# A change to a kernel

A Trainium2 kernel in raw Bass. Each change is traced through the code before it is run; then its result is given, and at the end why.

## The inputs

From the reference program:

~~~python
D_MODEL = 2048
BATCH = 1
SEQ = 512
DEPTH = 1
DEC_BATCH = 8
DEC_SEQ = 1
PAST_LEN = 2048
PAGE_SIZE = 128
N_HEADS = 16
N_KV_HEADS = 2
HEAD_DIM = 64
GROUP = N_HEADS // N_KV_HEADS
ATTN_WIDTH = N_HEADS * HEAD_DIM
KV_WIDTH = N_KV_HEADS * HEAD_DIM
WINDOW = 128
BLOCK = WINDOW
ROPE_THETA = 10000.0
CONV_WIDTH = D_MODEL // 2
CONV_K = 3
D_FF = 5632
PLE_DIM = 256
RMS_EPS = 1e-6
IN_COLS = ATTN_WIDTH + 2 * KV_WIDTH + 3 * CONV_WIDTH + 2 * D_MODEL
kernel_name = "hybrid_swa_sink_shortconv_convffn_step"
_drawn_inputs = setup_inputs
def setup_inputs(seed: int = 0) -> dict:
    key = jax.random.key(seed)
    ks = jax.random.split(key, 26)
    f32 = jnp.float32
    def nrm(k, shape, scale=1.0):
        return jax.random.normal(k, shape, f32) * scale
    def gain(k):
        return 1.0 + 0.05 * jax.random.normal(k, (DEPTH, D_MODEL), f32)
    return {
        "x_prompt": nrm(ks[0], (BATCH, SEQ, D_MODEL)),
        "x_sample": nrm(ks[1], (DEC_BATCH, DEC_SEQ, D_MODEL)),
        "state_attn_k": nrm(ks[2], (DEPTH, DEC_BATCH, WINDOW, N_KV_HEADS, HEAD_DIM)),
        "state_attn_v": nrm(ks[3], (DEPTH, DEC_BATCH, WINDOW, N_KV_HEADS, HEAD_DIM)),
        "state_conv": nrm(ks[4], (DEPTH, DEC_BATCH, CONV_K - 1, CONV_WIDTH)),
        "state_ffn_conv": nrm(ks[5], (DEPTH, DEC_BATCH, CONV_K - 1, D_FF)),
        "p_prompt": nrm(ks[6], (DEPTH, BATCH, SEQ, PLE_DIM)),
        "p_sample": nrm(ks[7], (DEPTH, DEC_BATCH, DEC_SEQ, PLE_DIM)),
        "norm_mix_pre": gain(ks[8]),
        "norm_mix_post": gain(ks[9]),
        "norm_ffn_pre": gain(ks[10]),
        "norm_ffn_post": gain(ks[11]),
        "w_in": nrm(ks[12], (DEPTH, D_MODEL, IN_COLS), D_MODEL ** -0.5),
        "attn_sinks": nrm(ks[13], (DEPTH, N_HEADS), 0.5),
        "conv_w": nrm(ks[14], (DEPTH, CONV_K, CONV_WIDTH), CONV_K ** -0.5),
        "w_attn_branch": nrm(ks[15], (DEPTH, ATTN_WIDTH, D_MODEL), ATTN_WIDTH ** -0.5),
        "w_conv_branch": nrm(ks[16], (DEPTH, CONV_WIDTH, D_MODEL), CONV_WIDTH ** -0.5),
        "b_gate": nrm(ks[17], (DEPTH, 2, D_MODEL), 0.02),
        "w_o": nrm(ks[18], (DEPTH, D_MODEL, D_MODEL), D_MODEL ** -0.5),
        "w_ffn_up": nrm(ks[19], (DEPTH, D_MODEL, 2 * D_FF), D_MODEL ** -0.5),
        "ffn_conv_w": nrm(ks[20], (DEPTH, CONV_K, D_FF), CONV_K ** -0.5),
        "ffn_conv_b": nrm(ks[21], (DEPTH, D_FF), 0.02),
        "w_ffn_down": nrm(ks[22], (DEPTH, D_FF, D_MODEL), D_FF ** -0.5),
        "w_ple": nrm(ks[23], (DEPTH, PLE_DIM, D_MODEL), PLE_DIM ** -0.5),
        "w_ple_gate": nrm(ks[24], (DEPTH, D_MODEL, D_MODEL), D_MODEL ** -0.5),
    }
def setup_inputs(seed=0):
    import zlib
    import numpy as np
    out = dict(_drawn_inputs(seed))
    spreads = {}
    factors = {'attn_sinks': 8.0, 'b_gate': 8.0, 'ffn_conv_b': 5.062}
    for name, (base, spread) in spreads.items():
        noise = np.random.default_rng([zlib.crc32(name.encode()), seed]).standard_normal(out[name].shape)
        drawn = base * np.exp(spread * noise) if base else spread * noise
        out[name] = __import__('jax').numpy.asarray(drawn.astype(out[name].dtype))
    for name, factor in factors.items():
        out[name] = (out[name] * factor).astype(out[name].dtype)
    return out
~~~

## The kernel

This version passes the check below. Parts that the changes do not touch are left out, as marked.

~~~python
from contextlib import ExitStack
import concourse.bass as bass
from concourse import mybir
import numpy as np
P = 128
D = 2048
KD = D // P
TP, TS = 512, 8
T = TP + TS
HALF = T // 2
HD, NH, NKV, GRP = 64, 16, 2, 8
KA = NH * HD // P
FF = 5632
KF = FF // P
PLE = 256
KP = PLE // P
BLK = 128
NB = TP // BLK
EPS = 1e-6
SCALE = HD ** -0.5
KH = 8
U_Q, U_CONV, U_SIG = 2, 6, 18
U_BR = 32
U_AT = U_BR + KD // 2
U_O = U_AT + KD // 2
U_UP = U_O + KD // 2
U_DOWN = U_UP + KF
DOWN_NK = (8, 8, 6)
U_GATE = U_DOWN + 8 * 3
U_END = U_GATE + KD // 2
SETS = ((0, U_BR, 8), (U_O, 8, 8), (U_UP, KF, 8),
        (U_DOWN, 8, 8), (U_DOWN + 8, 8, 8), (U_DOWN + 16, 8, 6), (U_GATE, 8, 8))
NBR = 2 * KD
PLAIN = (0, U_UP, U_GATE)
CONV_H = 14 * U_BR + 7 * (U_AT - U_BR)
BR_H = 14 * U_BR + 7 * (U_O - U_BR)
PLE_H = BR_H + 14 * (U_UP - U_O)
NPH = 8
R_CONV = U_BR + 1
R_O = R_CONV + KD // 2
R_PLE = R_O + KD // 2
NR = R_PLE + 1 + U_END - U_UP
def kind(u):
    return "g" if u < U_Q or u >= U_SIG else "q" if u < U_CONV else "CuB"[(u - U_CONV) % 3]
def gate_of(u):
    return u if u < U_Q else u - U_SIG + U_Q
ATT = {U_CONV + 7: 0, U_CONV + 10: 1, **{U_SIG + n: n + 2 for n in range(14)}}
# ... lines 48 to 53 stand in the diff
def gates_of(u):
    m = 2 * (u - U_BR)
    first = [m - 1] if u > U_BR and u != U_AT else []
    late = [LATE_GATES[u]] if u in LATE_GATES else []
    return first + late + ([m] if u not in (U_AT - 1, U_O) else [])
GATES = [m for u in range(U_BR, U_O + 1) for m in gates_of(u)]
GATE_AT = {m: p for p, m in enumerate(GATES)}
TURN = {u + 1: n for u, n in ATT.items() if u != LAST}
STORING = [u for u in range(U_BR) if kind(u) in "qgB"]
def stores_before(u):
    return sum(w < u and w % 2 == u % 2 for w in STORING)
def h_of(u, j, h=0):
    if u < U_BR:
        return 14 * u + 2 * j + h
    if u < U_O:
        return 14 * U_BR + 7 * (u - U_BR) + j
    return BR_H + 14 * (u - U_O) + 2 * j + h + (NPH if u >= U_UP else 0)
def r_of(u):
    if u < U_BR:
        return u + 1
    if u < U_O:
        return R_CONV + (u - U_BR) // 2
    return R_O + u - U_O + (1 if u >= U_UP else 0)
def unit_of(r):
    if r < R_CONV:
        return r - 1
    if r < R_O:
        return U_BR + 2 * (r - R_CONV) + 1
    return U_O + r - R_O - (1 if r > R_PLE else 0)
C_MIXPRE, C_MIXPOST, C_FFNPRE, C_FFNPOST = 0, KD, 2 * KD, 3 * KD
C_CONVW = 4 * KD
C_BGATE = C_CONVW + 3 * KA
C_FCONVW = C_BGATE + 2 * KD
C_FCONVB = C_FCONVW + 3 * KF
NCHAN = C_FCONVB + KF
def build(nc, sstream, x_in, p_in, chan_in, sinkp_in, sinks_in, cstate_in, fstate_in,
# ... lines 90 to 93 left out
    with ExitStack() as ctx:
# ... lines 95 to 110 left out
        def sub(name, shape, dt=f32):
            t_ = at(name, shape, o[0], dt)
            o[0] += -(-int(np.prod(shape[1:])) // 8) * 32
# ... lines 114 to 146 left out
        kT_sb = sub("kT_sb", [P, BLK + T])
        v_tok = sub("v_tok", [P, NB + 1, P])
# ... lines 149 to 167 left out
        SR = 3 * 32 + GRP
        k_cache = sub("k_cache", [P, TS, BLK])
        v_cache = sub("v_cache", [P, TS, P])
        ss_sb = sub("ss_sb", [SR, TS // 2, BLK])
# ... lines 172 to 178 left out
        q_blk = [sub(f"q_blk{i}", [P, 2, BLK]) for i in range(2)]
        before = sub("before", [P, BLK])
        half_of = sub("half_of", [P, 2, BLK])
        s_sb = sub("s_sb", [P, 4, BLK])
        pT_sb = sub("pT_sb", [P, 2, 4, BLK])
        aw = sub("aw", [P, 2, T])
# ... lines 185 to 225 left out
        SPAN = 87
# ... lines 227 to 247 left out
        pair = [ctx.enter_context(nc.psum_tensor(f"pair{i}", [P, 2, 512], f32)) for i in range(4)]
        bank = [pair[2][:, 0, :], pair[2][:, 1, :], pair[3][:, 0, :], pair[3][:, 1, :]]
        def keys_of(g, j):
            return bank[g].rearrange("p (v j s) -> p v j s", v=2, j=2)[:, :, j, :]
# ... lines 252 to 255 left out
        def both(i):
            return pair[i][:, :, 0:HALF]
# ... lines 258 to 309 left out
        PLE_S = len(SPLIT)
# ... lines 311 to 355 left out
        def halves(s, h):
            kh = SETS[s][2] // 2
            return slice(h * kh, (h + 1) * kh)
# ... lines 359 to 373 left out
        def sem(name):
            return ctx.enter_context(nc.semaphore(name))
# ... lines 376 to 396 left out
        pool_set = sem("pool_set")
# ... lines 398 to 403 left out
        v_stored = sem("v_stored")
# ... lines 405 to 427 left out
        a_rdy = sem("a_rdy")
# ... lines 429 to 491 left out
        def rows_merged(eng, rows):
            eng.wait_ge(merged_ready, rows)
        block = ctx.enter_context(nc.Block())
        @block.sync
        def _(sp):
# ... lines 497 to 513 left out
            def kv_piece(q, a, b, done):
                c = slice(a % KH * P, (a % KH + b - a) * P)
# ... lines 516 to 591 left out
            sp.wait_ge(a_rdy, 16)
# ... lines 593 to 753 left out
        def _(pe):
            def quarter_of(k):
                return s_raw[0][k // KH], s_raw[0][2 + k // KH], slice(k % KH * P, (k % KH + 1) * P)
            def x_half(k, h):
                return raw4[:, 2 * (k // KH) + h, k % KH, :]
            def square_sum():
                pe.wait_ge(sq_added, KD - 1)
                for h in range(2):
                    mm = pe.matmul(pair[1][:, h, 0:HALF], ones[:, :],
                                   sqacc1[:, h * HALF:(h + 1) * HALF], start=True, stop=True)
                mm.then_inc(sum_ready, 1)
            pe.wait_ge(pool_set, 1)
            for n in range(9):
                pe.matmul(pair[0][:, 0, 0:P], ones[:, :], ones[:, :], start=True, stop=True)
            for k in range(KD):
# ... lines 769 to 771 left out
                for n, w in enumerate(quarter_of(k)[:2]):
# ... lines 773 to 776 left out
                    for h in range(2):
                        mm = pe.matmul(pair[2 + n][:, h, 0:HALF], w[:, quarter_of(k)[2]], x_half(k, h),
                                       start=k == 0, stop=k == KD - 1, skip_group_check=True)
                mm.then_inc(kv_used, 1)
            def v_turn():
                pe.wait_ge(scaled, 4)
                for b in range(NB):
                    pe.transpose(bank[2][:, b * P:(b + 1) * P], vT_sb[:, b * P:(b + 1) * P],
                                 ident[:, :])
                pe.transpose(bank[3][0:TS, 0:P], vT_sb[:, TP:T], ident[:, :]).then_inc(v_turned, 1)
            def sample_scores():
                pe.wait_ge(qs_rdy, KA)
                pe.wait_ge(k_placed, 1)
                pe.wait_ge(kc_in, 48)
                for g in range(NKV):
                    for n in range(TS):
                        r = 32 * (2 * g + n % 2)
                        mm = pe.matmul(bank[2 * g][r:r + GRP, (n // 2) * P:(n // 2 + 1) * P],
                                       q_s[HD * g:HD * g + HD, :, n],
                                       k_cache[HD * g:HD * g + HD, n, :], start=True, stop=True)
                    mm.then_inc(sample_pe, 1)
            def sample_turn():
                pe.wait_ge(sample_dve, 3)
                for n in range(TS // 2):
                    mm = pe.transpose(bank[1][:, n * SR:(n + 1) * SR], ss_sb[:, n, :],
                                      ident[0:SR, 0:SR])
                mm.then_inc(sample_pe, 1)
            def sample_values():
                pe.wait_ge(sample_dve, 4)
                for g in range(NKV):
                    for n in range(TS):
                        r = 32 * (2 * g + n % 2)
                        mm = pe.matmul(bank[0][HD * g:HD * g + HD, n * TS:(n + 1) * TS],
                                       v_cache[:, n, HD * g:HD * g + HD], pTs_sb[:, n // 2, r:r + GRP],
                                       start=True, stop=True)
                mm.then_inc(sample_pe, 1)
            def scores(n):
                blk, w = step_of(n)
                pe.wait_ge(q_in[n % 2], 16 * (n // 2 + 1))
                if n == 0:
# ... lines 817 to 829 stand in the diff
                for h in range(4):
                    mm = pe.transpose(bank[3][:, h * BLK:(h + 1) * BLK], s_sb[:, h, :], ident[:, :])
                mm.then_inc(pT_ready, 1)
            def values(n):
                blk = step_of(n)[0]
# ... lines 835 to 846 stand in the diff
                    return {0: v_turn}
                if u == U_CONV + 3:
                    return {0: sample_scores}
                if u == U_CONV + 4:
                    return {0: sample_turn, 3: sample_values}
                here = {}
                if u in TURN or u in ATT:
                    here[-1] = lambda: (scores(ATT[u]) if u in ATT else None,
                                        values(TURN[u]) if u in TURN else None)
                if u in ATT:
                    here[4] = lambda: turn(ATT[u])
                if u == LAST:
                    here[5] = lambda: values(ATT[u])
                return here
            banks = [(0, 0), (0, 1), (1, 0), (1, 1)]
            def bank_of(j, parity):
                a, b = banks[(parity, 3, parity, 2, parity, 3, parity)[j]]
                return pair[a][:, b, 0:HALF]
            def banks_free(s, u, j, parity):
                copies = 1 - earlier(u, s)
                if j == 0 and not (isinstance(u, int) and u < 2):
                    pe.wait_ge(c21_out, u - 1)
                if j == 1 and not (isinstance(u, int) and u == 0):
                    pe.wait_ge(c12_out, u)
                if j == 2:
                    pe.wait_ge(r1_out, u + copies)
                if j == 3 and not (isinstance(u, int) and u == 0):
                    pe.wait_ge(c11_out, u)
                if j == 4:
                    pe.wait_ge(r2_out, u + copies)
                if j == 5:
                    pe.wait_ge(r5_out, u + copies)
                if j == 6:
                    pe.wait_ge(c22_out, u + 1)
                if isinstance(u, int) and u - 1 in PLAIN and j == 3:
# ... lines 882 to 884 left out
            def x_sum(n):
# ... lines 886 to 888 left out
                for h in range(2):
                    mm = pe.matmul(pair[2][:, h, 0:HALF], ones[:, :],
                                   sq_x[n % 7][:, h * HALF:(h + 1) * HALF],
                                   start=n == 0, stop=False, skip_group_check=True)
                mm.then_inc(xsq_summed, 1)
            def rest_of_sum():
                pe.wait_ge(sq_added, KD - 1 + KD - 7)
                for h in range(2):
                    mm = pe.matmul(pair[2][:, h, 0:HALF], ones[:, :],
                                   sq_sum[:, h * HALF:(h + 1) * HALF],
                                   start=False, stop=True, skip_group_check=True)
                mm.then_inc(sum_ready, 1)
            def plain_unit(s, also={}):
# ... lines 902 to 911 left out
                for k in range(nk * 2):
# ... lines 913 to 921 left out
                    for row, n, h in blocks(k):
# ... lines 923 to 927 left out
                        mm = pe.matmul(pair[a][:, b, 0:HALF],
                                       s_raw[r % 2][2 * n + k // KH][:, row % KH * P:(row % KH + 1) * P], src,
                                       start=row == 0, stop=row == nk * 2 - 1, skip_group_check=True)
                    if k >= 2:
                        mm.then_inc(v_used, 1)
                    if k in also:
                        also[k]()
            def split_plain_unit():
                pe.wait_ge(root_rdy, 1)
                for k in range(KD):
# ... lines 938 to 946 left out
                    for (wt, r), (n, h, b) in order:
                        mm = pe.matmul(pair[h][:, b, 0:HALF],
# ... lines 949 to 951 left out
                                       stop=k == KD - 1 and r is x_lo, skip_group_check=True)
                        if k == KD - 1 and r is x_lo and (n, h) == (0, 0):
                            mm.then_inc(v_used, 1)
                    if k >= 3:
                        mm.then_inc(v_used, 1)
            def raw_product(s, u, j, parity):
# ... lines 958 to 963 left out
                for h in range(2):
# ... lines 965 to 981 left out
                    for kk in range(kh):
# ... lines 983 to 985 left out
                        mm = pe.matmul(out, w[:, kk * P:kk * P + P], src[:, k, :],
                                       start=j in (0, 1, 3) and k == 0, stop=k == nk - 1,
                                       skip_group_check=True)
                    mm.then_inc(v_used, 1)
# ... lines 990 to 1002 left out
            def split_product(s, u, j, parity, weights):
# ... lines 1004 to 1008 left out
                for h in range(2):
# ... lines 1010 to 1012 left out
                    for kk in range(kh):
                        k = h * kh + kk
                        for n, (wt, r) in enumerate(((v_hi, hi), (v_hi, lo), (v_lo, hi))):
                            mm = pe.matmul(out, wt[:, slot, kk * P:kk * P + P], r[:, k, :],
                                           start=j in (0, 1, 3) and k == 0 and n == 0,
                                           stop=k == nk - 1 and n == 2,
                                           skip_group_check=True)
                    mm.then_inc(v_used, 1)
# ... lines 1021 to 1038 left out
            def half_sums(phase):
                pe.wait_ge(sq_h_added, added_squares(phase, 31))
                pe.matmul(pair[2][:, 1, 0:HALF], ones[:, :], sq_acc[:, 1, :],
                          start=True, stop=True).then_inc(half_rdy, 1)
                pe.matmul(pair[2][:, 0, 0:HALF], ones[:, :], sq_acc[:, 0, :],
                          start=True, stop=False)
            def last_square(phase):
                pe.wait_ge(sq_h_rdy, 32 * phase + 32)
                pe.matmul(pair[2][:, 0, 0:HALF], ones[:, :], sq_h[:, 1, :],
                          start=False, stop=True).then_inc(half_rdy, 1)
            def token_sums(h, squares, first, last):
                for b, t in enumerate(SPANS):
                    mm = pe.matmul(pair[2][0:SPAN, h, 504 + b:505 + b], squares[:, t:t + SPAN], ones[:, 0:1],
                                   start=first and b == 0, stop=last, skip_group_check=True)
                if last:
                    mm.then_inc(half_rdy, 1)
            def spread(h):
                pe.wait_ge(inverted, 2 - h)
                for b, t in enumerate(SPANS):
                    mm = pe.matmul(pair[2][:, h, t:t + SPAN],
                                   inv[0:SPAN, 3 * h + b:3 * h + b + 1].to_broadcast([SPAN, P]),
                                   spread_id[0:SPAN, 0:SPAN], start=True, stop=True, skip_group_check=True)
                mm.then_inc(half_rdy, 1)
            def ple_tile(t):
# ... lines 1063 to 1075 left out
                for kk in range(KP):
                    w = slice((2 * (t % 2) + kk) * P, (2 * (t % 2) + kk + 1) * P)
                    for n, (wt, r) in enumerate(((v_hi, p_hi), (v_hi, p_lo), (v_lo, p_hi))):
                        for h in range(2):
                            mm = pe.matmul(pair[acc][:, h, 0:HALF], wt[:, (PLE_S + i) % 4, w],
                                           r[:, kk, h * HALF:(h + 1) * HALF],
                                           start=kk == 0 and n == 0, stop=kk == KP - 1 and n == 2)
                mm.then_inc(v_used if t % 2 else ple_done, 1)
# ... lines 1084 to 1087 left out
            def branch_unit(u):
                hi, lo = (cf_hi, cf_lo) if u < U_AT else (af_hi, af_lo)
                for j in range(7):
# ... lines 1091 to 1096 left out
                    for k in range(KC):
                        for i, (wt, r) in enumerate(((v_hi, hi[j]), (v_hi, lo[j]), (v_lo, hi[j]))):
                            mm = pe.matmul(out, wt[:, n % 4, k * P:k * P + P], r[:, k, :],
                                           start=j in (0, 1, 3) and k == 0 and i == 0,
                                           stop=k == KC - 1 and i == 2, skip_group_check=True)
                    mm.then_inc(v_used, 1)
# ... lines 1103 to 1113 left out
            for s in range(2, S_GATE + 1):
                if s == S_GATE:
# ... lines 1116 to 1118 left out
                    for n in range(2):
                        pe.matmul(pair[3][:, 1, 0:HALF], ones[:, :], chan[:, 0:HALF], start=True, stop=True)
# ... lines 1121 to 1124 left out
                    pe.matmul(pair[3][:, 1, 0:HALF], ones[:, :], chan[:, 0:HALF], start=True, stop=True)
# ... lines 1126 to 1128 left out
        def _(act):
            def warm(func, n):
                nc.scalar.activation(table_out[:, n:n + 1], chan[:, 0:1], func)
            def root(n):
                act.wait_ge(sum_ready, n + 1)
                act.wait_ge(pool_set, 2)
                nc.scalar.activation(two(rstd[:, :]), both(2 if n else 1), ACT.Sqrt, scale=1.0 / D,
                                     bias=eps).then_inc(root_rdy, 1)
            def half_root(phase, h):
                if phase == 0:
                    act.wait_ge(half_rdy, 2 - h)
                    nc.scalar.activation(rstd[:, h * HALF:(h + 1) * HALF], pair[2][:, h, 0:HALF], ACT.Sqrt,
# ... lines 1141 to 1143 left out
                nc.scalar.activation(inv[0:SPAN, 3 * h:3 * h + 3], pair[2][0:SPAN, h, 504:507], ACT.Sqrt,
# ... lines 1145 to 1162 left out
            act.wait_ge(pool_set, 1)
# ... lines 1164 to 1221 left out
            def copied(u, j, dst, done):
                act.wait_ge(v_used, h_of(u, j, 1) + 1)
                a, b = ((0, u % 2), (1, 1), (0, u % 2))[j]
                nc.scalar.activation(dst, pair[a][:, b, 0:HALF], ACT.Copy).then_inc(done, 1)
            def fourth(u, dst):
                act.wait_ge(v_used, h_of(u, 6, 1) + 1)
                nc.scalar.activation(dst, pair[0][:, u % 2, 0:HALF], ACT.Copy).then_inc(c21_out, 1)
# ... lines 1229 to 1271 left out
            def plain_unit(s, d11, d12, d22, d21):
# ... lines 1273 to 1283 left out
                for dst, (a, b), done in ((d11, (3, 0) if u else (0, 1), c11_out), (d12, (1, 1), c12_out),
# ... lines 1285 to 1287 left out
                    nc.scalar.activation(dst, pair[a][:, b, 0:HALF], ACT.Copy).then_inc(done, 1)
# ... lines 1289 to 1329 left out
            def y_square(u, m):
# ... lines 1331 to 1336 left out
                if u == U_UP - 1 and m == 3:
                    act.wait_ge(v_used, h_of(u, 6, 1) + 1)
                    src = pair[0][:, u % 2, 0:HALF]
# ... lines 1340 to 1364 left out
                return evac
            def p_high():
                act.wait_ge(p_ready, 16)
                for k in range(KP):
                    nc.scalar.activation(p_hi[:, k, :], p_raw[:, k, :], ACT.Copy).then_inc(p_split_hi, 1)
            def wo_evac(u, i):
                y_evac(True, True)(u, i)
                if u == U_UP - 1 and i == 7:
                    p_high()
            def sigmoid_g(u, n):
                if u == 0:
                    act.wait_ge(scaled, n + 1)
                for e in ((c11_out, c12_out), (c22_out, c21_out))[n]:
                    act.wait_ge(e, u + 1)
                i = gate_of(u)
                act.wait_ge(bias_half, 1)
                nc.scalar.activation(d_h[u % 2][:, n, :], d_h[u % 2][:, n, :], ACT.Tanh, scale=0.5,
                                     bias=chan[:, C_BGATE + KD * n + i:C_BGATE + KD * n + i + 1])\
                  .then_inc(gate_rdy, 1)
            def exponentials(n):
                act.wait_ge(m_ready, n + 1)
                if n:
                    act.wait_ge(pT_ready, n)
                for h in range(4):
                    nc.scalar.activation(s_sb[:, h, :], current(h // 2)[:, h % 2, :], ACT.Exp, scale=SCALE,
                                         bias=small[:, 1, h:h + 1],
                                         accum_out=small[:, 3, h:h + 1])
                nc.scalar.activation(small[:, 4, 0:4], small[:, 2, 0:4], ACT.Exp)\
                  .then_inc(e_ready, 1)
            def attention_out(n):
                blk, w = step_of(n)
                if blk == 0:
                    act.wait_ge(as_rdy, 1)
                    if w:
                        act.wait_ge(af_stored, 32 * w)
                    nc.scalar.activation(aw[:, :, TP:T], as_st[:, 2 * w:2 * w + 2, :], ACT.Copy)
                act.wait_ge(pv_ready, n + 1)
                nc.scalar.activation(aw[:, :, blk * BLK:(blk + 1) * BLK],
                                     bank[2][:, 0:256].rearrange("p (v s) -> p v s", v=2),
                                     ACT.Copy).then_inc(a_rdy, 1)
            def conv_first(m):
                for n in range(2):
                    act.wait_ge(z_rdy, 2 * m + n + 1)
                    if m:
                        act.wait_ge(cf_stored, 16 * m)
                    c = C_CONVW + 2 * KA + 2 * m + n
                    nc.scalar.activation(cv[n][:, 0:TP], d_h[(U_CONV + 3 * m + 1) % 2][:, n, 0:TP],
                                         ACT.Copy, scale=chan[:, c:c + 1]).then_inc(conv_tap, 1)
            def sample_scaled():
                act.wait_ge(sample_pe, 2)
                act.wait_ge(pool_set, 5)
                for r in (64, 96):
                    nc.scalar.activation(ss_sb[r:r + GRP, :, :],
                                         bank[2][r:r + GRP, :].rearrange("p (n s) -> p n s", n=TS // 2),
                                         ACT.Copy, scale=SCALE).then_inc(sample_act, 1)
            def sample_exp():
                act.wait_ge(sample_dve, 2)
                nc.scalar.activation(ss_sb[:, :, :], ss_sb[:, :, :], ACT.Exp).then_inc(sample_act, 1)
                nc.scalar.activation(small[0:SR, 2, 0:4], small[0:SR, 1, 0:4], ACT.Exp)\
                  .then_inc(sample_act, 1)
            def h_evac(u, i):
                d, k = d_h[u % 2], kind(u)
                late = 7 if u == 1 else 0
                if i == 0 and 1 < u < U_CONV + 3:
                    fourth(u - 1, d_h[(u - 1) % 2][:, 1, 0:HALF])
                if u and kind(u - 1) == "g" and i - late in (0, 1):
                    sigmoid_g(u - 1, i - late)
                if i == (0 if is_first(u) else 1):
                    if stores_before(u):
                        act.wait_ge(h_stored[u % 2], 16 * stores_before(u))
                    if k == "B":
                        act.wait_ge(z_rdy, 2 * ((u - U_CONV) // 3) + 2)
                    if U_CONV + 3 <= u <= U_SIG + 1 and kind(u - 2) == "u":
                        act.wait_ge(cv_rdy, 2 * ((u - 2 - U_CONV) // 3) + 1)
                    copied(u, 0, d[:, 0, 0:HALF], r1_out)
                if i == 3:
# ... lines 1441 to 1644 left out
            def last_sigmoids():
# ... lines 1646 to 1651 left out
                nc.scalar.activation(d[:, 1, 0:HALF], pair[0][:, u % 2, 0:HALF], ACT.Sigmoid)\
# ... lines 1653 to 1655 left out
        def _(dve):
# ... lines 1657 to 1705 left out
                dve.tensor_tensor(x_tile(k), x_tile(k), two(rstd[:, :]), ALU.mult).then_inc(h_rdy, 1)
            def states():
                dve.wait_ge(tab_ready, 16 * 7)
                for nb, wcol, state, dst in ((KA, C_CONVW, cst_sb, cs_s), (KF, C_FCONVW, fst_sb, fs_s)):
                    if nb == KF:
                        dve.wait_ge(state_done, 1)
                    for j, o_ in ((0, dst), (1, cst_tmp)):
                        st.done(dve.tensor_tensor(
                            o_[:, 0:nb, :], state[:, :, :, j],
                            chan[:, wcol + nb * j:wcol + nb * (j + 1)].unsqueeze(2)
                            .to_broadcast([P, nb, TS]), ALU.mult))
                    st.wait()
                    dve.tensor_tensor(dst[:, 0:nb, :], dst[:, 0:nb, :], cst_tmp[:, 0:nb, :],
                                      ALU.add).then_inc(state_done, 1)
            def kv_evac(n):
                dve.wait_ge(kv_used, KD)
                dve.tensor_tensor(two((k_in, vT_sb)[n][:, :]), both(2 + n), two(rstd[:, :]), ALU.mult)\
                   .then_inc(scaled, 1)
            def sine(r):
                dve.wait_ge(rope_in[r % 2], 64 * (r // 2 + 1))
                if r == 0:
                    dve.wait_ge(tab_ready, 16 * 7)
                dve.tensor_tensor(rope_s[r % 2][:, :], rope_s[r % 2][:, :], sin[:, :], ALU.mult)\
                   .then_inc(rope_mul, 1)
            def cosine(r):
                src = d_h[(U_Q + r // 2) % 2][:, r % 2, :] if r < KA else k_in[:, :]
                dve.wait_ge(rope_in[r % 2], 64 * (r // 2 + 1))
                dve.tensor_tensor(src, src, cos[:, :], ALU.mult).then_inc(rope_mul, 1)
            def turn_q(r):
                src = d_h[(U_Q + r // 2) % 2][:, r % 2, :] if r < KA else k_in[:, :]
                dst = src if r < KA else kT_sb[:, BLK:BLK + T]
                dve.wait_ge(rope_mul, 2 * r + 2)
                dve.tensor_tensor(dst, src, rope_s[r % 2][:, :], ALU.add).then_inc(rope_done, 1)
            def q_sample(r):
                dve.wait_ge(rope_done, r + 1)
# ... lines 1741 to 1748 stand in the diff
                dve.tensor_copy(k_cache[:, :, 0], kT_sb[:, BLK + TP:BLK + T]).then_inc(k_placed, 1)
            sm = small[0:SR, :, 0:TS // 2]
            def per_row(col):
                return sm[:, col, :].unsqueeze(2).to_broadcast([SR, TS // 2, BLK])
            def sample_max():
                dve.wait_ge(sample_pe, 1)
                dve.wait_ge(pool_set, 5)
                for r in (0, 32):
                    st.done(dve.tensor_scalar(ss_sb[r:r + GRP, :, :],
                                              bank[0][r:r + GRP, :].rearrange("p (n s) -> p n s", n=TS // 2),
                                              SCALE, None, ALU.mult))
                st.wait()
                dve.wait_ge(sample_act, 2)
                st.done(dve.tensor_reduce(sm[:, 0, :], ss_sb[:, :, :], AX.X, ALU.max))
            def sample_shift():
                st.wait()
                st.done(dve.tensor_scalar(sm[:, 0, :], sm[:, 0, :], sinks[0:SR, :], None, ALU.max))
                st.wait()
                dve.tensor_scalar(sm[:, 1, :], sm[:, 0, :], -1.0, sinks[0:SR, :], ALU.mult, ALU.add)\
                   .then_inc(sample_dve, 1)
                dve.tensor_tensor(ss_sb[:, :, :], ss_sb[:, :, :], per_row(0), ALU.subtract)\
                   .then_inc(sample_dve, 1)
            def sample_prob():
                dve.wait_ge(sample_act, 4)
                st.done(dve.tensor_reduce(sm[:, 3, :], ss_sb[:, :, :], AX.X, ALU.add))
                st.wait()
                st.done(dve.tensor_tensor(sm[:, 3, :], sm[:, 3, :], sm[:, 2, :], ALU.add))
                st.wait()
                st.done(dve.reciprocal(sm[:, 4, :], sm[:, 3, :]))
                st.wait()
                dve.tensor_tensor(ss_sb[:, :, :], ss_sb[:, :, :], per_row(4), ALU.mult)\
                   .then_inc(sample_dve, 1)
            def sample_turned():
                dve.wait_ge(sample_pe, 3)
                dve.tensor_copy(pTs_sb[:, :, :],
                                bank[1][:, 0:TS // 2 * SR].rearrange("p (a b) -> p a b", a=TS // 2))\
                   .then_inc(sample_dve, 1)
            def sample_out():
                dve.wait_ge(sample_pe, 4)
                dve.tensor_copy(as_st[:, :, :],
                                bank[0][:, 0:TS * GRP].rearrange("p (n t) -> p t n", n=TS))\
                   .then_inc(as_rdy, 1)
            def wrap(n, g):
# ... lines 1792 to 1794 left out
                here = before[:, :].unsqueeze(1).to_broadcast([P, 2, BLK])
                data = previous(g) if first_key(n) == 0 else here
                dve.copy_predicated(current(g), here.bitcast(mybir.dt.uint32), data).then_inc(wrapped, 1)
            def shifts(n):
                w = step_of(n)[1]
                sk = sinkp[:, 4 * w:4 * w + 4]
                for g in range(NKV):
# ... lines 1802 to 1811 left out
            def probabilities(n):
# ... lines 1813 to 1818 left out
                dve.tensor_tensor(s_sb[:, :, :], s_sb[:, :, :],
                                  small[:, 5, 0:4].unsqueeze(2).to_broadcast([P, 4, BLK]),
                                  ALU.mult).then_inc(prob_ready, 1)
            def turned(n):
# ... lines 1823 to 1825 left out
                for j in range(2):
                    dve.tensor_tensor(pT_sb[:, j, :, :], bank[3].rearrange("p (h s) -> p h s", h=4),
                                      half_of[:, j, :].unsqueeze(1).to_broadcast([P, 4, BLK]),
# ... lines 1829 to 1883 left out
            def attention_form(w, j):
                to = last_forms if w == 3 else cv_forms
                b11, b12, b21, b22 = aw[:, 0, 0:HALF], aw[:, 0, HALF:T], aw[:, 1, 0:HALF], aw[:, 1, HALF:T]
                if j == 1:
                    dve.wait_ge(a_rdy, 4 * w + 4)
# ... lines 1889 to 1999 left out
            def x_bank(u):
                return pair[0][:, u % 2, 0:HALF]
            y_bank, z_bank = pair[1][:, 0, 0:HALF], pair[1][:, 1, 0:HALF]
# ... lines 2003 to 2471 left out
            def last_x():
# ... lines 2473 to 2478 left out
                def half_product(k, h):
                    row = y_sb[:, k, h * HALF:(h + 1) * HALF]
                    return dve.scalar_tensor_tensor(out=row, in0=row, scalar=gain(k),
                                                    in1=pair[2][:, h, 0:HALF], op0=ALU.mult, op1=ALU.mult)
# ... lines 2483 to 2639 left out
            dve.wait_ge(pool_set, 7)
# ... lines 2641 to 2705 left out
        def _(pool):
            pool.memset(ones[:, :], 1.0).then_inc(pool_set, 1)
            pool.memset(eps, EPS).then_inc(pool_set, 1)
            pool.memset(kT_sb[:, 0:BLK], 0.0).then_inc(pool_set, 1)
            pool.memset(v_tok[:, 0, :], 0.0).then_inc(pool_set, 1)
# ... lines 2711 to 2725 left out
            def first_part(u):
                w, h = max(u - 2, U_BR - 1), u % 2
                c = slice(h * 4 * P, (h + 1) * 4 * P)
                pool.wait_ge(v_lo_rdy, s_of(w, 1, h) + 1)
                pool.wait_ge(s2_done, sums_of(w, h))
                pool.dma_start(s_one[:, c], sstream[r_of(u), 2, :, c]).then_inc(s1_pair[h], 16)
            def second_part(u):
                h = u % 2
                c = slice(h * 4 * P, (h + 1) * 4 * P)
                pool.wait_ge(s1_pair[h], 32 * ((u - U_BR) // 2) + 16)
                pool.dma_start(s_one[:, c], sstream[r_of(u), 3, :, c], accum_op=ALU.add).then_inc(s1_pair[h], 16)
            def half_turn(r):
                u = U_Q + r // 2
                if r < KA:
                    for n in ((c11_out, c12_out), (c22_out, c21_out))[r % 2]:
                        pool.wait_ge(n, u + 1)
                    src = d_h[u % 2][:, r % 2, :]
                else:
                    src = k_in
                if r >= 2:
                    pool.wait_ge(rope_done, r - 1)
                for to, of in ((0, 32), (32, 0), (64, 96), (96, 64)):
                    pool.dma_start(rope_s[r % 2][to:to + 32, :], src[of:of + 32, :])\
                        .then_inc(rope_in[r % 2], 16)
            add_first_sum(2)
            for u in range(U_Q, U_CONV):
                add_first_sum(u + 1)
                if u == U_Q:
                    pool.wait_ge(h_rdy, KD)
                    pool.wait_ge(scaled, 4)
                    pool.memset(sq_acc[:, :, :], 0.0).then_inc(sq_h_added, 1)
                    pool.dma_start(vT_out, vT_sb[:, TP - BLK:T]).then_inc(tail_out, 16)
                half_turn(2 * (u - U_Q))
                half_turn(2 * (u - U_Q) + 1)
            add_first_sum(U_CONV + 1)
            half_turn(KA)
            add_first_sum(U_CONV + 2)
            pool.wait_ge(rope_done, KA + 1)
# ... lines 2764 to 2770 stand in the diff
            pool.dma_start(v_cache[0:1, :, :], v_new[:, :]).then_inc(kc_in, 16)
            pool.memset(ss_sb[:, :, :], 0.0).then_inc(pool_set, 1)
            add_first_sum(U_CONV + 4)
            add_first_sum(U_CONV + 5)
            pool.wait_ge(as_rdy, 1)
            def q_load(n):
                blk, w = step_of(n)
                pool.dma_start(q_blk[n % 2][:, :, :],
                               q_scr[:, 2 * w:2 * w + 2, blk * BLK:(blk + 1) * BLK])\
                    .then_inc(q_in[n % 2], 16)
            for i in range(2):
                pool.wait_ge(h_stored[i], 16 * stores_before(U_CONV + i))
            pool.dma_start(before[:, :], mask_in[:, 0, :]).then_inc(mask_ready, 16)
            pool.dma_start(half_of[:, :, :], mask_in[:, 1:3, :]).then_inc(mask_ready, 16)
            q_load(0)
            q_load(1)
            for n in range(16):
                if n + 2 < 16:
                    pool.wait_ge(sc_ready, 2 * n + 2)
                    q_load(n + 2)
                if n == 2:
                    add_first_sum(U_SIG + 1)
                if n == 14:
                    first_part(U_BR)
                    first_part(U_BR + 1)
                    second_part(U_BR)
                    second_part(U_BR + 1)
                if n % 4 == 3:
                    w = n // 4
                    if w == 3:
                        first_part(U_BR + 2)
                        second_part(U_BR + 2)
                        first_part(U_BR + 3)
                        second_part(U_BR + 3)
                    pool.wait_ge(af_rdy, 4 * w + 4)
                    pool.dma_start(af_scr[0:4, :, w, :].rearrange("n p t -> p n t"),
                                   aw.rearrange("p r (h t) -> p (r h) t", h=2)).then_inc(af_stored, 16)
# ... lines 2808 to 2820 left out
            for z in fzb:
                pool.memset(z[:, 0:2], 0.0).then_inc(pool_set, 1)
# ... lines 2823 to 2828 left out
def kernel(**inputs):
    import concourse.bacc as bacc
    from concourse.bass_utils import run_bass_kernel_spmd
    v = {n: np.asarray(a) for n, a in inputs.items()}
    f = np.float32
    pairs = np.concatenate([np.r_[HD * t:HD * t + HD, HD * (t + GRP):HD * (t + GRP) + HD]
                            for t in range(GRP)])
    w_in, up, down = v["w_in"][0], v["w_ffn_up"][0], v["w_ffn_down"][0]
    qw, kvw = w_in[:, 0:NH * HD], w_in[:, NH * HD:NH * HD + 2 * P]
    c0 = NH * HD + 2 * P
    cw = KA * P
    def quads(w1, w2, k1, k2):
        nk, nt = len(k1), w1.shape[1] // P
        out = np.zeros((nt, 4, P, KH * P), f)
        for n, (w, k) in enumerate(((w1, k1), (w1, k2), (w2, k1), (w2, k2))):
            rows = np.concatenate([w[P * b:P * b + P] for b in k])
            out[:, n, :, :nk * P] = (rows.reshape(nk, P, nt, P).transpose(2, 1, 0, 3)
# ... lines 2846 to 2859 left out
    conv = np.stack([pairs_of(w_in[:, c0 + o:c0 + o + cw]) for o in (cw, 2 * cw, 0)], 1)
    sparts = [quads(kvw[:, 0:P], kvw[:, P:2 * P], lower, upper), gates[0:U_Q], pairs_of(qw[:, pairs]),
              conv.reshape(-1, 4, P, KH * P), gates[U_Q:],
              conv_pairs(v["w_conv_branch"][0]), conv_pairs(v["w_attn_branch"][0][pairs]),
              pairs_of(v["w_o"][0]), ple, quads(up[:, :FF], up[:, FF:], lower, upper)]
    for c, nk in enumerate(DOWN_NK):
        sparts.append(quads(tiles(down, 0), tiles(down, 1), range(16 * c, 16 * c + nk),
                            range(16 * c + nk, 16 * c + 2 * nk)))
    sparts.append(pairs_of(v["w_ple_gate"][0]))
    sstream = np.concatenate(sparts)
    def fmajor(a):
        return a.T.reshape(a.shape[1] // P, P, a.shape[0]).transpose(1, 0, 2)
    def cols(a):
        return a.reshape(a.shape[0], -1, P).transpose(2, 0, 1).reshape(P, -1)
    x = fmajor(np.concatenate([v["x_prompt"][0], v["x_sample"][:, 0]]))
    p = fmajor(np.concatenate([v["p_prompt"][0, 0], v["p_sample"][0, :, 0]]))
    chan = np.concatenate([cols(v["norm_mix_pre"]), cols(v["norm_mix_post"]),
                           cols(v["norm_ffn_pre"]), cols(v["norm_ffn_post"]),
                           cols(v["conv_w"][0]), cols(v["b_gate"][0]),
                           cols(v["ffn_conv_w"][0]), cols(v["ffn_conv_b"])], 1)
    sk = v["attn_sinks"][0].reshape(NKV, 4, 2)
    sinkp = np.broadcast_to(sk.transpose(1, 0, 2).reshape(1, NH), (P, NH))
    sinks = np.zeros((P, 1), f)
    for quadrant in range(4):
        g0 = GRP * (quadrant // 2)
        sinks[32 * quadrant:32 * quadrant + GRP, 0] = v["attn_sinks"][0][g0:g0 + GRP]
    def state(a, k):
        return a.reshape(TS, 2, k, P).transpose(3, 2, 0, 1)
    ks = v["state_attn_k"][0].reshape(TS, BLK, P)
    vs = v["state_attn_v"][0].reshape(TS, BLK, P)
    eye = np.eye(P, dtype=f)
    inv = (f(10000.0) ** (-np.arange(HD // 2, dtype=f) / f(HD // 2))).astype(f)
    pos = np.concatenate([np.arange(TP), np.full(TS, 2048)]).astype(f)
    ang = (pos[None, :] * inv[:, None]).astype(f)
# ... lines 2894 to 2900 stand in the diff
        kcache=ks[:, 1:].transpose(2, 0, 1), vcache=vs[:, 1:].transpose(1, 0, 2),
        kstate=ks[:, 1:], vstate=vs[:, 1:],
        cst1=v["state_conv"][0][:, 1], fst1=v["state_ffn_conv"][0][:, 1],
        ident=eye, rots=rots, mask=mask.astype(f))
    outs = dict(y=(KD, P, T), kT=(P, BLK + TS), vT=(P, BLK + TS), ctail=(P, KA, TS + 2),
                ftail=(P, KF, TS + 2), kold=(TS, BLK - 1, P), vold=(TS, BLK - 1, P),
                cold=(TS, KA * P), fold=(TS, FF))
    nc = bacc.Bacc("TRN2", target_bir_lowering=False, num_devices=1)
    arrays, args = {}, []
    for name, a in feeds.items():
        arrays[f"in_{name}"] = np.ascontiguousarray(a)
        args.append(nc.dram_tensor(f"in_{name}", list(a.shape), mybir.dt.from_np(a.dtype),
                                   kind="ExternalInput").ap())
    for name, shape in outs.items():
        args.append(nc.dram_tensor(f"out_{name}", list(shape), mybir.dt.float32,
                                   kind="ExternalOutput").ap())
    build(nc, *args)
    r = run_bass_kernel_spmd(nc, [arrays], core_ids=[0]).results[0]
    g = {n: np.asarray(r[f"out_{n}"]) for n in outs}
    def tmajor(a):
        return a.transpose(2, 1, 0).reshape(a.shape[2], -1)
    y = g["y"].reshape(D, T).T
    kt, vt = g["kT"].T, g["vT"].T
    ct, ft = tmajor(g["ctail"]), tmajor(g["ftail"])
    def new_state(old, new):
        return np.concatenate([old, new], 1)
    kn, vn = (new_state(o, t[BLK:, None]).reshape(1, TS, BLK, NKV, HD)
              for o, t in ((g["kold"], kt), (g["vold"], vt)))
    cn, fn = (new_state(o[:, None], t[2:, None])[None] for o, t in ((g["cold"], ct), (g["fold"], ft)))
    c = np.ascontiguousarray
    return (c(y[:TP])[None], c(y[TP:])[:, None],
            c(kt[:BLK]).reshape(1, 1, BLK, NKV, HD), c(vt[:BLK]).reshape(1, 1, BLK, NKV, HD),
            c(ct[:2])[None, None], c(ft[:2])[None, None], kn, vn, cn, fn)
~~~

## The check

Each version is built for the chip and then run in the instruction-level simulator with its race detector on. The run must end, and the outputs must be finite and agree with the reference within bounds. A version can fail by a data race, a semaphore race, a deadlock, NaN or inf, wrong values, a read of memory that it has not written, or a refusal by the build. The simulator fills memory that was never written with NaN and refuses most reads of bytes that still belong to an earlier tile. The race detector takes semaphore waits and drains, with what follows from them, as order. Queue order serves between TensorE's matmuls and transposes, except in the row-tile case below; on another engine it does not order a compute instruction's write after an earlier compute instruction's read, whatever the distance. It also counts as data races, when nothing orders them, two engines on one PSUM bank and 32-partition quadrant, reads included; two matmuls from different row tiles of one tiling mode into one bank and quadrant; and two Pool instructions in which different Q7 cores both read or both write the same 16 partitions, the cores being counted from each operand's start partition. A wait on an engine's compute instruction covers its earlier compute instructions. Most reads of SBUF or PSUM bytes last written under another tensor's name are refused, padding included.

## Change 1, to the kernel above

~~~diff
--- before.py
+++ after.py
@@ -48,6 +48,9 @@
 LAST = max(ATT)
 def first_key(n):
     return BLK if n % 4 == 0 else 0
+HB64 = BLK // 2
+def window(n, i):
+    return max(first_key(n), HB64 * i), BLK + HB64 * (i + 1)
 def step_of(n):
     return n % 4, n // 4
 LATE_GATES = {U_AT + 2: KD - 2, U_AT + 4: KD - 1}
@@ -817,13 +820,14 @@
                     pe.wait_ge(as_rdy, 1)
                 else:
                     pe.wait_ge(e_ready, n)
-                key = first_key(n)
                 for g in range(NKV):
                     for v in range(2):
-                        mm = pe.matmul(bank[g][:, v * 256 + key:(v + 1) * 256],
-                                       q_blk[n % 2][HD * g:HD * g + HD, v, :],
-                                       kT_sb[HD * g:HD * g + HD, blk * BLK + key:(blk + 2) * BLK],
-                                       start=True, stop=True)
+                        for i in range(2):
+                            a, b = window(n, i)
+                            mm = pe.matmul(bank[g][HB64 * i:HB64 * i + HB64, v * 256 + a:v * 256 + b],
+                                           q_blk[n % 2][HD * g:HD * g + HD, v, HB64 * i:HB64 * i + HB64],
+                                           kT_sb[HD * g:HD * g + HD, blk * BLK + a:blk * BLK + b],
+                                           start=True, stop=True)
                     mm.then_inc(sc_ready, 1)
             def turn(n):
                 pe.wait_ge(prob_ready, n + 1)
@@ -835,12 +839,17 @@
                 pe.wait_ge(pT_out, 2 * n + 2)
                 if n:
                     pe.wait_ge(a_rdy, n)
-                j0 = first_key(n) // BLK
+                out = bank[2][:, 0:2 * BLK].rearrange("p (v s) -> p v s", v=2)
                 for g in range(NKV):
-                    for j in range(j0, 2):
-                        mm = pe.matmul(bank[2][HD * g:HD * g + HD, 0:2 * BLK],
-                                       v_tok[:, blk + j, HD * g:HD * g + HD],
-                                       pT_sb[:, j, 2 * g:2 * g + 2, :], start=(j == j0), stop=(j == 1))
+                    pe.matmul(bank[2][HD * g:HD * g + HD, 0:2 * BLK], v_tok[:, blk, HD * g:HD * g + HD],
+                              pT_sb[:, 0, 2 * g:2 * g + 2, :], start=True, stop=False, skip_group_check=True)
+                for i in range(0 if blk else 1, 2):
+                    k = slice(HB64 * i, HB64 * i + HB64)
+                    for g in range(NKV):
+                        mm = pe.matmul(out[HD * g:HD * g + HD, :, k],
+                                       v_tok[k, blk - 1 + 2 * i, HD * g:HD * g + HD],
+                                       pT_sb[k, 1, 2 * g:2 * g + 2, k], start=False, stop=True,
+                                       skip_group_check=True)
                 mm.then_inc(pv_ready, 1)
             def between(u):
                 if u == U_CONV + 1:
@@ -1741,8 +1750,11 @@
                 dve.tensor_copy(q_s[:, r, :], d_h[(U_Q + r // 2) % 2][:, r % 2, TP:T]).then_inc(qs_rdy, 1)
             def v_tokens():
                 dve.wait_ge(v_turned, 1)
-                dve.tensor_copy(v_tok[:, 1:NB + 1, :], bank[2].rearrange("p (b s) -> p b s", b=NB))\
-                   .then_inc(v_stored, 1)
+                dve.wait_ge(pool_set, 4)
+                for i in range(2):
+                    k = slice(HB64 * i, HB64 * i + HB64)
+                    dve.tensor_copy(v_tok[k, i:NB + i, :], bank[2][k, :].rearrange("p (b s) -> p b s", b=NB))\
+                       .then_inc(v_stored, 1)
                 dve.tensor_copy(v_new[:, :], bank[3][0:TS, 0:P]).then_inc(v_stored, 1)
             def place_k():
                 dve.wait_ge(rope_done, KA + 1)
@@ -2764,7 +2776,7 @@
             pool.dma_start(kT_out, kT_sb[:, TP:BLK + T]).then_inc(tail_out, 16)
             pool.dma_start(k_cache[:, :, 1:BLK], kcache_in).then_inc(kc_in, 16)
             add_first_sum(U_CONV + 3)
-            pool.wait_ge(v_stored, 2)
+            pool.wait_ge(v_stored, 3)
             pool.wait_ge(state_done, 2)
             pool.wait_ge(tail_out, 32)
             pool.dma_start(v_cache[1:BLK, :, :], vcache_in).then_inc(kc_in, 16)
@@ -2894,7 +2906,9 @@
     rots = np.stack([np.tile(np.cos(ang), (4, 1)),
                      np.tile(np.concatenate([-np.sin(ang), np.sin(ang)]), (2, 1))]).astype(f)
     qi, ci = np.arange(BLK)[:, None], np.arange(BLK)[None, :]
-    mask = np.stack([np.where(ci > qi, -1e30, 0.0), qi > ci, qi <= ci], 1)
+    low = qi < HB64
+    mask = np.stack([np.where(ci > qi, -1e30, 0.0), np.where(low, qi <= ci, qi > ci),
+                     np.where(low, qi > ci, qi <= ci)], 1)
     feeds = dict(
         sstream=sstream, x=x, p=p, chan=chan, sinkp=sinkp, sinks=sinks,
         cstate=state(v["state_conv"][0], KA), fstate=state(v["state_ffn_conv"][0], KF),
~~~

### Trace

1. The diff, hunk by hunk.
 - `HB64 = 64` and `window(n, i)`: the key span for each 64-query half.
 - `scores`: each 128-query matmul into `bank[g]` becomes two with 64 output partitions. `key` goes.
 - `values`: one full-K matmul per `g` into `bank[2]`, then matmuls with K=64 into column halves of the same bank, `start=False`.
 - `v_tokens`: two half-partition copies into `v_tok`, offset by one slot, plus a wait on `pool_set`.
 - Pool: the wait on `v_stored` goes from 2 to 3.
 - `mask`: channels 1 and 2 swap for rows at or above 64.

2. Window bounds. Query q needs relative keys q+1 to q+128.
 - Half 0 (q 0..63) needs 1..191, and `window(1, 0)` gives 0..192.
 - Half 1 (q 64..127) needs 65..255, and `window(1, 1)` gives 64..256.
 - With n=0 the starts are 128, giving 128..192 and 128..256.
 - The last trip, n=15, has blk 3: kT columns 384..576 and 448..640. `kT_sb` is 128+520=648 wide, so both are in bounds.
 
 The spans cover the causal window.

3. What do the columns left unwritten in `bank[g]` do? `wrap` copies `previous` into `current` where ci > qi.
 - Half 0 leaves current ci 64..127 unwritten. All of these exceed qi, so they are overwritten, by -1e30 (`here`) at n%4==0 and by written previous columns otherwise.
 - Half 1 leaves previous ci 0..63 unwritten. The predicate is false there, so no such value is selected.

 The data operand still names those bytes. On partitions 64..127 they are columns 0..63 and 256..319.
 - `bank[1]` got columns 0..415 on all partitions from `sample_turn` (4 × SR=104).
 - `bank[0]` got 0:260 from the K/V projection and 0:64 from `sample_values`. The `sample_scores` rows in `bank[0]` are 0..7 and 32..39.

 Columns 260..319 of `bank[0]`, partitions 64..127, therefore have no printed writer before n=1. A possible read of never-written PSUM stands here. Its values are discarded, so no NaN reaches `current`; whether the masked read alone is refused is not shown.

4. Row tiles in `scores`. Rows start at `HD * g`, so g=0 and g=1 are row tiles 0 and 64. Their outputs go to `bank[0]` and `bank[1]`, which are different banks. Within one g, the two matmuls share the row tile and differ in output partitions, 0..63 against 64..127. No two row tiles meet in a bank. `start=True` on each of these clears only the bank × the quadrants written, and v=0 is complete, with no accumulation pending, when v=1 begins. This closes.

5. `v_tok` layout. i=0 puts the low half of block b in slot b (0..3). i=1 puts the high half of block b in slot b+1 (1..4).
 - Slot 0's high half stays at Pool's memset zero.
 - The memset and the new copy now overlap in slot 0, low half. `dve.wait_ge(pool_set, 4)` orders them: the fourth increment is that memset, after `ones`, `eps` and `kT_sb`.
 - Slot 4's low half has no writer. Is it read? The full matmul reads slot `blk` at most 3. i=0 reads `blk - 1` at most 2. i=1 reads slot `blk + 1` at most 4, rows 64..127 only. It is not read.

6. Masks against slots. In `pT_sb` the partition is the key and the column is the query.
 - j=0 holds low keys with key <= query (current block) and high keys with key > query (previous block). Slot `blk` holds exactly low current and high previous.
 - j=1 low holds key > query, nonzero only for queries below 63. It pairs with slot `blk - 1` low, the previous block, columns 0..63.
 - j=1 high holds key <= query, so queries are at least 64. It pairs with slot `blk + 1` high, columns 64..127.
 - At blk=0, i=0 is skipped. The high previous term multiplies zeros.

 The arithmetic is right.

7. `v_stored`. Two half copies plus `v_new` make three increments, and the Pool waits for 3 before it moves `v_new`. Both DVE copies keep partition start equal on both sides (0/0, 64/64). The count matches and no printed wait on this semaphore expects the old total.

8. `values`, accumulation. The first matmul of g=0 starts quadrants 0 and 1 of `bank[2]` over 256 columns, and that of g=1 starts quadrants 2 and 3. The later ones use `start=False` on columns whose bits are set, so they add. The bits belong to bank × quadrant, so the second start does not clear the first group's. The flags are sound.

9. `values`, row tiles. Does queue order hold between these matmuls? Take n=1, blk=1, so i runs over 0 and 1.
 - i=0: `v_tok[0:64, 0, ...]` with `pT_sb[0:64, 1, ...]`, row tile 0, K=64, output `out[HD * g:HD * g + HD, :, 0:64]`.
 - i=1: `v_tok[64:128, 2, ...]` with `pT_sb[64:128, 1, ...]`, row tile 64, K=64, output the same partitions, columns 64..127.

 Both have M=64 and K=64, which is one tiling mode. For g=0 both write `bank[2]`, quadrants 0 and 1. For g=1 both write `bank[2]`, quadrants 2 and 3. The columns are disjoint, but the Trainium skill's PSUM page says that different row tiles cannot access one bank at the same time, that two such writes into one bank × quadrant raise PSUM_COLLISION, and that software must order them.

10. Is there an order between them? The sequence is (i=0,g=0), (i=0,g=1), (i=1,g=0), (i=1,g=1). The only semaphore action is `mm.then_inc(pv_ready, 1)` after the last. No `wait_ge` stands between the i=0 and i=1 passes. One matmul at another column tile intervenes, which is neither a wait nor a drain. The check excepts row tiles from queue order. In n=0, i=0 is absent and only full-K matmuls precede i=1, so the pair first arises at n=1 and recurs at every n with blk 1 to 3, twelve steps in all. The removed code had K=128 in every matmul here, hence one row tile. The older `sample_scores`, which also has two row tiles, uses `bank[2 * g]`, a separate bank for each.

11. Weighing. The conflict of steps 9 and 10 is certain on every schedule, since nothing printed orders the two row tiles into `bank[2]`. The masked stale read in step 3 comes slightly earlier but its values are never selected, so it ranks second. The forecast is a data race, a PSUM bank conflict between row tiles in `values(1)`.

Verdict before the run: it fails with a data race (chance of passing: 8 in 100).

### Result

The version read memory that it had not written, or went out of bounds.

~~~text
RuntimeError: Attempt to read data for psum tensor pair2 (id: 3) accessed memory that's partially uninitialized
~~~

## Trying a fix

Step 3 found this: `pair2` holds `bank[0]`, whose columns 260..319 on partitions 64..127 `wrap(1)` names unwritten. Reads of `current` may reach columns 448..511 too. DVE must fill the gaps before `as_rdy`. Steps 9 and 10 stand, so `values` needs a wait between passes.

~~~diff
--- before.py
+++ after.py
@@ -430,4 +430,5 @@
         pv_ready = sem("pv_ready")
         a_rdy = sem("a_rdy")
+        low_added = sem("low_added")
         af_rdy = sem("af_rdy")
         af_stored = sem("af_stored")
@@ -851,4 +852,7 @@
                                        pT_sb[k, 1, 2 * g:2 * g + 2, k], start=False, stop=True,
                                        skip_group_check=True)
+                    if i == 0:
+                        mm.then_inc(low_added, 1)
+                        pe.wait_ge(low_added, 3 * (n // 4) + blk)
                 mm.then_inc(pv_ready, 1)
             def between(u):
@@ -1798,4 +1802,6 @@
             def sample_out():
                 dve.wait_ge(sample_pe, 4)
+                dve.memset(bank[0][:, TS * GRP:512], 0.0)
+                dve.memset(bank[1][:, TS // 2 * SR:512], 0.0)
                 dve.tensor_copy(as_st[:, :, :],
                                 bank[0][:, 0:TS * GRP].rearrange("p (n t) -> p t n", n=TS))\
~~~

The fills cover `bank[0]` from column 64 and `bank[1]` from 416. `sample_pe` at 4 puts them after the sample reads, and `as_rdy` puts them before `scores(0)`. The new semaphore counts blocks 1 to 3 of each group of four, so the wait at `3 * (n // 4) + blk` separates the row tiles. The risks are one more semaphore, a left-out user of these banks, and the `stop=False` columns of block 0. They weigh less than the two closed faults. Chance of passing: 83 in 100.

The patched version passed the check.

The run confirms that the two additions together pass; the patched version was not run on a chip. The semaphore cures the row-tile conflict, and its one wait also holds `g=0` for the low pass of `g=1`, slightly more than the check's rule by bank and quadrant asks. The fills give the read bytes a writer, though the mask discards their values. They change no result on a chip and serve only the check. The message names `pair2`, which holds `bank[0]` and `bank[1]`, but not the instruction. The definitions of `current` and `previous` are left out, so `wrap(1)` as the reader is traced from `keys_of`, and `wrap(0)` fits too if the copy counts as a read of its destination. No run tested the wait or the `bank[1]` fill alone.

## Why change 1 failed

The check refuses a read of unwritten memory, and its text makes no exception for a mask. Before the change, `scores` wrote all 128 query rows from `key` on. Here only the checker objects, as the mask selects no such value. By the PSUM page, different row tiles may not write one bank and quadrant at once; K=128 everywhere in `values` kept them to one row tile. No run reported that conflict.

The trace in hindsight. Step 3 left it that "whether the masked read alone is refused is not shown", which the check's text settles. Step 3 also closed n=0 with "all of these exceed qi", without treating `current(g)` as an operand possibly read, in which v=1 columns 448..511 had no full writer.

Step 11 then put this read second, although it said that the read "comes slightly earlier". `wrap(1)` must precede `values(1)` through the softmax and `prob_ready`, so the read is met first.

Step 1 also misread the mask, without effect on the verdict: channels 1 and 2 swap for rows below 64 (`np.where(low, qi <= ci, qi > ci)` replaces `qi > ci`), not for rows at or above 64. Step 6 uses the masks as they are.

The failing run did not reach the row-tile conflict of steps 9 and 10. By the Trainium skill's PSUM page it could raise `PSUM_COLLISION` on a chip; not run. The patched version puts a wait between the two passes.

To carry over. When a matmul's output is narrowed because a later predicated copy discards the rest, list which bytes of the copy's whole operands have an earlier writer on the first trips, per partition half and bank, and count a discarded read as a read for this checker.
